# A change to a kernel

A Trainium2 kernel in raw Bass. Each change is traced through the code before it is run; then its result is given, and at the end why.

## The inputs

From the reference program:

~~~python
D_MODEL = 2048
BATCH = 1
SEQ = 256
DEPTH = 1
DEC_BATCH = 1
DEC_SEQ = 1024
PAST_LEN = 512
GRID_W = 64
NA_HEADS = 16
HEAD_DIM = 64
NA_WIDTH = NA_HEADS * HEAD_DIM
POOL_WINDOWS = (2, 4, 8, 16)
N_POOL = len(POOL_WINDOWS)
POOL_WIDTH = D_MODEL // 2
POOL_GROUP = POOL_WIDTH // N_POOL
MIX_WIDTH = NA_WIDTH + POOL_WIDTH
IN_WIDTH = 3 * NA_WIDTH + POOL_WIDTH
NA_MAX_ROWS = 8
NA_COLS = 16
Q_BLOCK_ROWS_MAX = 8
Q_BLOCK_COLS = 16
CTX_Q_BLOCK = 128
N_EXPERTS = 16
EC_CAPACITY_FACTOR = 2
D_EXPERT = 1024
N_MOD = 6
RMS_EPS = 1e-6
NEG_INF = -1e30
kernel_name = "hybrid_na_pool_ec_diffusion_step"
_drawn_inputs = setup_inputs
def setup_inputs(seed: int = 0) -> dict:
    key = jax.random.key(seed)
    ks = jax.random.split(key, 20)
    nrm = lambda k, shape, s: jax.random.normal(k, shape, jnp.float32) * s
    return {
        'x_prompt': nrm(ks[0], (BATCH, SEQ, D_MODEL), 1.0),
        'x_sample': nrm(ks[1], (DEC_BATCH, DEC_SEQ, D_MODEL), 1.0),
        'cache_k': nrm(ks[2], (DEC_BATCH, DEPTH, PAST_LEN, NA_HEADS, HEAD_DIM), 1.0),
        'cache_v': nrm(ks[3], (DEC_BATCH, DEPTH, PAST_LEN, NA_HEADS, HEAD_DIM), 1.0),
        'c': nrm(ks[4], (DEC_BATCH, D_MODEL), 1.0),
        'c_ctx': nrm(ks[5], (D_MODEL,), 1.0),
        'w_mod': nrm(ks[6], (DEPTH, D_MODEL, N_MOD * D_MODEL), D_MODEL ** -0.5),
        'b_mod': nrm(ks[7], (DEPTH, N_MOD * D_MODEL), 0.02),
        'norm_mix': 1.0 + nrm(ks[8], (DEPTH, D_MODEL), 0.02),
        'norm_ffn': 1.0 + nrm(ks[9], (DEPTH, D_MODEL), 0.02),
        'w_in': nrm(ks[10], (DEPTH, D_MODEL, IN_WIDTH), D_MODEL ** -0.5),
        'rpb': nrm(ks[11], (DEPTH, NA_HEADS, 2 * NA_MAX_ROWS - 1, 2 * NA_COLS - 1), 0.1),
        'w_pool': nrm(ks[12], (DEPTH, N_POOL, POOL_GROUP, POOL_GROUP), POOL_GROUP ** -0.5),
        'pool_scale': 1.0 + nrm(ks[13], (DEPTH, POOL_WIDTH), 0.1),
        'w_out': nrm(ks[14], (DEPTH, MIX_WIDTH, D_MODEL), MIX_WIDTH ** -0.5),
        'w_router': nrm(ks[15], (DEPTH, D_MODEL, N_EXPERTS), D_MODEL ** -0.5),
        'w_gate': nrm(ks[16], (DEPTH, N_EXPERTS, D_MODEL, D_EXPERT), D_MODEL ** -0.5),
        'w_up': nrm(ks[17], (DEPTH, N_EXPERTS, D_MODEL, D_EXPERT), D_MODEL ** -0.5),
        'w_down': nrm(ks[18], (DEPTH, N_EXPERTS, D_EXPERT, D_MODEL), D_EXPERT ** -0.5),
        'norm_final': 1.0 + nrm(ks[19], (D_MODEL,), 0.02),
    }
def setup_inputs(seed=0):
    import zlib
    import numpy as np
    out = dict(_drawn_inputs(seed))
    spreads = {}
    factors = {'norm_mix': 2.837,
     'rpb': 8.0,
     'norm_final': 8.427,
     'cache_k': 8.0,
     'cache_v': 8.0,
     'norm_ffn': 4.887}
    for name, (base, spread) in spreads.items():
        noise = np.random.default_rng([zlib.crc32(name.encode()), seed]).standard_normal(out[name].shape)
        drawn = base * np.exp(spread * noise) if base else spread * noise
        out[name] = __import__('jax').numpy.asarray(drawn.astype(out[name].dtype))
    for name, factor in factors.items():
        out[name] = (out[name] * factor).astype(out[name].dtype)
    return out
~~~

## The kernel

This version passes the check below. Parts that the changes do not touch are left out, as marked.

~~~python
from contextlib import ExitStack
import numpy as np
import concourse.bass as bass
from concourse import mybir
ACT = mybir.ActivationFunctionType
ALU = mybir.AluOpType
AX = mybir.AxisListType
F32 = mybir.dt.float32
F32R = mybir.dt.float32r
U32 = mybir.dt.uint32
ds = bass.ds
P = 128
D = 2048
KD = D // P
LAT, CTX = 1024, 256
TOK = LAT + CTX
PAST = 512
H, DH = 16, 64
# ... lines 19 to 27 left out
E = 16
FE = 1024
KF = FE // P
CAP_L, CAP_C = 2 * LAT // E, 2 * CTX // E
CAP = CAP_L + CAP_C
EPS = 1e-6
# ... lines 34 to 36 left out
TPG = GT // P
CH = 4096
CW = CH // KD
# ... lines 40 to 46 left out
def block_diffusion_step(nc, xcat, condT, bmodT, normmT, normfT, nfin, poolsT, w_mod, w_in, wpool,
                         w_out, wrT, w_gate, w_up, w_down, kcT, vcache, biasE, masks, invcnt, identity,
                         y_prompt, y_sample, new_k, new_v):
    projT = nc.dram_tensor("projT", [IN_W, TOK], F32, kind="Internal").ap()
    mixhi_d = nc.dram_tensor("mixhi", [MIX_W, TOK], F32, kind="Internal").ap()
    mixlo_d = nc.dram_tensor("mixlo", [MIX_W, TOK], F32, kind="Internal").ap()
    mean_d = nc.dram_tensor("window_mean_less_u", [2 * (D - NA_W), TOK], F32, kind="Internal").ap()
    wp_d = nc.dram_tensor("w_pool_by_block", [D - NA_W, 2, P], F32, kind="Internal").ap()
    y_d = nc.dram_tensor("y_resid", [TOK, D], F32, kind="Internal").ap()
    xn_d = nc.dram_tensor("x_ffn_normed", [TOK, D], F32, kind="Internal").ap()
    with ExitStack() as top:
        def sem(name):
            return top.enter_context(nc.semaphore(name))
        def sb(name, shape, dt=F32):
            return top.enter_context(nc.sbuf_tensor(name, shape, dt))
        ps = top.enter_context(nc.psum_tensor("ps", [P, 8, 512], F32))
        ident = sb("ident", [P, P])
        modT = sb("modT", [P, 96, 2])
# ... lines 65 to 70 left out
        addT = sb("addT", [P, 2, KD])
        with nc.sbuf_tensor("xT", [P, KD, TOK], F32, side="right") as xT:
            mod_first(nc, sem, locals(), xT)
            input_projection(nc, sem, locals(), xT)
        attention(nc, sem, locals())
        output_projection(nc, sem, locals())
        with ExitStack() as route:
            top_route = route
            idxL = route.enter_context(nc.sbuf_tensor("idxL", [P, E + 1], U32))
# ... lines 80 to 85 stand in the diff
def w_chunk(w, col, width=CW):
    return w[:, ds(col, width)].rearrange("(k p) n -> p k n", p=P)
def mod_first(nc, sem, v, xT):
    ps, ident, modT, bmod, cT, nmT, mulT, addT, ones = (
        v[n] for n in ("ps", "ident", "modT", "bmod", "cT", "nmT", "mulT", "addT", "ones"))
    xcat = v["xcat"]
    NT = TOK // P
    NG = 4
    SL = 2 * D // CW // NG
    MB = CW // P
# ... lines 96 to 100 left out
    consts_in = sem("m_consts_in")
# ... lines 102 to 115 left out
    with ExitStack() as ctx:
        def sb(name, shape, dt=F32):
            return ctx.enter_context(nc.sbuf_tensor(name, shape, dt))
        raw = sb("m_raw", [P, SL, KD, CW])
# ... lines 120 to 122 left out
        junk = sb("m_junk", [P, D])
        stat = sb("m_stat", [P, 2, 2])
# ... lines 125 to 146 left out
        def _(act):
            def square(t):
                act.wait_ge(x_in[t % XS], 16 * (t // XS + 1))
                if t >= 2:
                    act.wait_ge(x_scaled, t - 1)
                nc.scalar.activation(junk[:], xt[:, t % XS, :], ACT.Square, accum_out=stat[:, t % 2, 0:1]
                                     ).then_inc(x_square, 1)
                act.wait_ge(x_rms, 3 * t + 1)
                nc.scalar.activation(stat[:, t % 2, 1:2], stat[:, t % 2, 0:1], ACT.Sqrt).then_inc(x_rms, 1)
# ... lines 156 to 218 left out
        def _(dve):
            nc.vector.memset(ones[:], 1.0)
            dve.wait_ge(cond_ready, 1)
            def scale_tile(t):
                st = stat[:, t % 2, :]
                dve.wait_ge(x_square, t + 1)
                nc.vector.tensor_scalar(st[:, 0:1], st[:, 0:1], 1.0 / D, EPS, ALU.mult, ALU.add).then_inc(x_rms, 1)
                dve.wait_ge(x_rms, 3 * t + 2)
                nc.vector.reciprocal(st[:, 0:1], st[:, 1:2]).then_inc(x_rms, 1)
                dve.wait_ge(x_rms, 3 * t + 3)
                nc.vector.tensor_scalar(xt[:, t % XS, :], xt[:, t % XS, :], st[:, 0:1], None, ALU.mult
                                        ).then_inc(x_scaled, 1)
# ... lines 231 to 256 left out
def input_projection(nc, sem, v, xT):
    ps, modT, bmod, cT, mulT, addT = (v[n] for n in ("ps", "modT", "bmod", "cT", "mulT", "addT"))
    projT, w_in, w_mod, ones = v["projT"], v["w_in"], v["w_mod"], v["ones"]
    NCH = IN_W // CW
    NQ = 4
    KQ = KD // NQ
    RING = 2
    MB0 = 2 * KD
    THIRDS = ((0, 512), (512, 512), (1024, 256))
# ... lines 266 to 269 left out
    w_loaded = [sem(f"p_w_loaded{s}") for s in range(RING)]
    w_hi_made = sem("p_w_hi_made")
    w_lo_made = sem("p_w_lo_made")
    piece_used = sem("p_piece_used")
# ... lines 274 to 280 left out
    with ExitStack() as ctx:
        def sb(name, shape, dt=F32):
            return ctx.enter_context(nc.sbuf_tensor(name, shape, dt))
# ... lines 284 to 286 left out
        raw = sb("p_raw", [P, RING, KQ, CW])
# ... lines 288 to 456 left out
def attention(nc, sem, v):
    ps, ident, projT, mean_d, wp_d = (v[n] for n in ("ps", "ident", "projT", "mean_d", "wp_d"))
# ... lines 459 to 462 left out
    CB = CTX // P
# ... lines 464 to 507 left out
    THIRDS = ((0, 512), (512, 512), (1024, 256))
# ... lines 509 to 520 left out
    with ExitStack() as ctx:
        def sb(name, shape, dt=F32):
            return ctx.enter_context(nc.sbuf_tensor(name, shape, dt))
# ... lines 524 to 536 left out
        V = sb("V", [P, 4, 4, P])
# ... lines 538 to 544 left out
        st = sb("a_st", [P, 4, 8])
        inv = sb("inv", [P, TOK])
# ... lines 547 to 549 left out
        mean = sb("a_mean", [P, 2, TOK])
# ... lines 551 to 558 left out
        def rows(section, j, first=0, n=TOK):
# ... lines 560 to 921 left out
        def _(pe):
# ... lines 923 to 991 left out
            def batch(j, n, pool=False):
# ... lines 993 to 995 left out
                if n < 4:
                    pe.wait_ge(v_laid, j * 4 + (n + 1))
                    tiles = [vL[:, n, rg * P:rg * P + P] for rg in range(4)]
                else:
                    pe.wait_ge(kx_in, j * 16 + 16)
                    tiles = [kx[:, b * P:b * P + P] for b in range(CB)]
# ... lines 1002 to 1027 left out
def output_projection(nc, sem, v):
    ps, ident, modT = v["ps"], v["ident"], v["modT"]
    xcat, w_out, y_d, mixhi_d, mixlo_d = (v[n] for n in ("xcat", "w_out", "y_d", "mixhi_d", "mixlo_d"))
    NCH = D // CW
    NP = 4
    SLOTS = 2 * NP
    gate_turned = sem("o_gate_turned")
    gate_read = sem("o_gate_read")
    mix_in = [sem(f"o_mix_in{q}") for q in range(4)]
    w_loaded = [sem(f"o_w_loaded{s}") for s in range(2)]
    w_hi_made = sem("o_w_hi_made")
    w_lo_made = sem("o_w_lo_made")
    piece_used = sem("o_piece_used")
# ... lines 1041 to 1045 left out
    with nc.sbuf_tensor("gate_row", [P, 2, D], F32) as gate_row:
        with ExitStack() as ctx:
            def sb(name, shape, dt=F32):
                return ctx.enter_context(nc.sbuf_tensor(name, shape, dt))
            mhi = sb("mhi", [P, KD, GT], F32R)
            mlo = sb("mlo", [P, KD, GT], F32R)
            raw = sb("o_raw", [P, 2, CH])
# ... lines 1053 to 1055 left out
            tmp = sb("o_tmp", [P, 2, CW])
# ... lines 1057 to 1065 left out
            def _(sp):
                def load_w(g, n, s):
                    sp.wait_ge(w_lo_made, g * (NCH * NP) + n * NP + NP)
                    sp.dma_start(slot(raw, s), w_chunk(w_out, n * CW)).then_inc(w_loaded[s], 16)
# ... lines 1070 to 1116 left out
            def _(dve):
# ... lines 1118 to 1132 left out
                def add_tile(g, n, t, s):
                    at = g * (NCH * TPG) + n * TPG + t
# ... lines 1135 to 1161 left out
            def _(pe):
                for c in range(2):
                    for b in range(4):
# ... lines 1165 to 1167 left out
                        for k in range(4):
                            col = modT[:, 32 + 4 * b + k, c:c + 1].broadcast_to([P, P])
# ... lines 1170 to 1181 left out
                def piece_there(g, i, s, q):
                    pe.wait_ge(w_lo_made, g * (NCH * NP) + i * (2 * NP) + (s * NP + q + 1 + SLOTS))
                def by_rows(g, i, s):
                    for k in range(KD):
# ... lines 1186 to 1194 left out
                        if k % 4 == 3 and k < KD - 1:
                            last.then_inc(piece_used, 1)
                def by_tiles(g, i, s):
                    for t in range(TPG):
                        free_bank(g, i, s, t)
                        for k in range(KD):
# ... lines 1201 to 1203 left out
                            if t == TPG - 1 and k % 4 == 3 and k < KD - 1:
                                last.then_inc(piece_used, 1)
                        last.then_inc(tile_done, 1)
                with pe.Fori(0, 2) as g:
                    by_rows(g, 0, 0)
                    by_tiles(g, 0, 1)
                    with pe.Fori(1, NCH // 2) as i:
                        for s in range(2):
# ... lines 1212 to 1411 stand in the diff
def experts(nc, sem, v):
    ps, ident, modT, mulT, addT = (v[n] for n in ("ps", "ident", "modT", "mulT", "addT"))
    y_d, xn_d, idxL, idxC, gL, gC = (v[n] for n in ("y_d", "xn_d", "idxL", "idxC", "gL", "gC"))
    NUP = 2 * FE // CW
    DW = CH // KF
    ND = D // DW
    NCH = NUP + ND
    NP = 4
    EP = NCH * NP
    SLOTS = 2 * NP
    NGR = 6
# ... lines 1423 to 1437 stand in the diff
    sum_read = sem("e_sum_read")
    sum_copied = sem("e_sum_copied")
    silu_made = sem("e_silu_made")
    h_made = sem("e_h_made")
    h_hi = sem("e_h_hi")
    h_lo = sem("e_h_lo")
    ys_made = sem("e_ys_made")
    affinity_set = sem("e_affinity_set")
    scattered = sem("e_scattered")
    ctx_low_copied = sem("e_ctx_low_copied")
    ctx_summed = sem("e_ctx_summed")
# ... lines 1449 to 1456 stand in the diff
        xg_c = sb("e_xg_c", [CAP_C, D])
        xs = sb("e_xs", [P, KD, 2 * CAP], F32R)
        tmp = sb("e_tmp", [P, XB, 3, CAP])
        gsum = sb("e_gsum", [P, 2, CAP])
        usum = sb("e_usum", [P, 2, CAP])
        gact = sb("e_gact", [P, 2, CAP])
        hf = sb("e_hf", [P, 2, CAP])
        h = sb("e_h", [P, KF, 2 * CAP], F32R)
        ys_l = sb("e_ys_l", [P, D])
        ys_c = sb("e_ys_c", [CAP_C, D])
        ctx_low = sb("e_ctx_low", [CAP_C, 2, DW])
        ctx_sum = sb("e_ctx_sum", [CAP_C, 2, DW])
        index_l = sb("e_index_l", [P, 1], U32)
        index_c = sb("e_index_c", [CAP_C, 1], U32)
        carried = sb("e_carried", [P, 1])
        aff_l = sb("e_aff_l", [P, 1])
        aff_c = sb("e_aff_c", [CAP_C, 1])
        block = ctx.enter_context(nc.Block())
        def piece(t, c, q):
            if c % NCH < NUP:
                b, half = divmod(q, 2)
                return t[:, c % 2, :].rearrange("p (k n) -> p k n", k=KD)[:, half * 8:half * 8 + 8, b * P:b * P + P]
            return t[:, c % 2, q * 1024:q * 1024 + 1024].rearrange("p (k n) -> p k n", k=8)
        @block.sync
# ... lines 1481 to 1496 stand in the diff
                nc.gpsimd.tensor_copy(index_l[:], idxL[:, ds(e, 1)]).then_inc(index_set, 1)
                nc.gpsimd.tensor_copy(index_c[:], idxC[0:CAP_C, ds(e, 1)]).then_inc(index_set, 1)
            def carry_waits():
                nc.gpsimd.tensor_tensor(carried[:], ident[:, 0:1], ident[:, 0:1], ALU.add)
            def gather():
                nc.gpsimd.indirect_dma_start(xg_l[:], None, xn_d, bass.IndirectOffsetOnAxis(index_l[:, 0:1], 0)
                                             ).then_inc(gathered, 16)
                nc.gpsimd.indirect_dma_start(xg_c[:], None, xn_d, bass.IndirectOffsetOnAxis(index_c[:, 0:1], 0)
                                             ).then_inc(gathered, 16)
            def add_to_y(e, indices_set):
# ... lines 1507 to 1510 left out
                for rows, index in ((ys_l, index_l), (ys_c, index_c)):
                    nc.gpsimd.indirect_dma_start(y_d, bass.IndirectOffsetOnAxis(index[:, 0:1], 0), rows[:], None,
                                                 compute_op=ALU.add).then_inc(scattered, 16)
# ... lines 1514 to 1530 left out
        def _(act):
# ... lines 1532 to 1568 left out
            def expert(e, last=False):
                for c in range(NCH):
# ... lines 1571 to 1588 left out
                    if c in (NUP + 1, NUP + 2) and not last:
                        modulate_xs(e + 1, TURNS[c - NUP - 1])
                        xs_high(e + 1, TURNS[c - NUP - 1])
                copy_ctx_low(e, ND - 1)
            make_hi(0, 0, range(NP))
            for groups in TURNS:
                modulate_xs(0, groups)
                xs_high(0, groups)
            with act.Fori(0, E - 1) as e:
                expert(e)
            expert(E - 1, True)
        @block.vector
# ... lines 1601 to 1610 stand in the diff
                    nc.vector.tensor_tensor(piece(wlo, c, q), piece(raw, c, q), piece(whi, c, q).bitcast(F32),
                                            ALU.subtract).then_inc(w_lo_made, 1)
            def build_xs(n, groups):
                for r in groups:
                    k0, k1 = GROUPS[r]
                    dve.wait_ge(xs_hi, n * NGR + r + 1)
                    nc.vector.tensor_tensor(xs[:, k0:k1, CAP:2 * CAP], tmp[:, r % XB, 0:k1 - k0, :],
                                            xs[:, k0:k1, 0:CAP].bitcast(F32), ALU.subtract).then_inc(xs_made, 1)
            def add_halves(e, j, what, b):
                bank = 2 * what + b
                dve.wait_ge(piece_used, e * EP + (2 * j + what) * NP + 2 * b + 2 + SLOTS)
                if what and j:
                    dve.wait_ge(h_made, e * KF + 2 * (j - 1) + b + 1 + AHEAD)
                elif what:
                    dve.wait_ge(h_made, e * KF + AHEAD)
                out = (gsum, usum)[what][:, b, :]
                nc.vector.tensor_copy(out, ps[:, bank, CAP:2 * CAP]).then_inc(sum_copied, 1)
                dve.wait_ge(sum_copied, e * (2 * NUP) + 4 * j + bank + 1)
                nc.vector.tensor_tensor(out, out, ps[:, bank, 0:CAP], ALU.add).then_inc(sum_read, 1)
            def multiply(e, j, b):
                dve.wait_ge(silu_made, e * KF + 2 * j + b + 1)
                dve.wait_ge(sum_read, e * (2 * NUP) + 4 * j + 2 + b + 1 + AHEAD)
                nc.vector.tensor_tensor(hf[:, b, :], gact[:, b, :], usum[:, b, :], ALU.mult).then_inc(h_made, 1)
            def h_low(e, j, b):
                dve.wait_ge(h_hi, e * KF + 2 * j + b + 1)
# ... lines 1636 to 1638 left out
                nc.vector.tensor_tensor(h[:, 2 * j + b, CAP + CAP_C:2 * CAP], full[:, 0:CAP_L], hi[:, 0:CAP_L],
                                        ALU.subtract).then_inc(h_lo, 1)
            def scale_ys(e, d):
                dve.wait_ge(piece_used, e * EP + (NUP + d) * NP + NP + SLOTS)
                cols = slice(d * DW, d * DW + DW)
                bank = 4 + (d % 2) * 2
# ... lines 1645 to 1654 left out
            def expert(e, last=False):
                for c in range(NCH):
# ... lines 1657 to 1668 left out
                    elif c == NUP:
                        h_low(e, KF // 2 - 1, 1)
                        dve.wait_ge(scattered, e * 32 + FIRST)
                        nc.vector.tensor_copy(aff_l[:], gL[:, ds(e, 1)]).then_inc(affinity_set, 1)
                        nc.vector.tensor_copy(aff_c[:], gC[0:CAP_C, ds(e, 1)]).then_inc(affinity_set, 1)
# ... lines 1674 to 1684 left out
                            multiply(e, j, 1)
                    elif c in (NUP + 1, NUP + 2) and not last:
                        build_xs(e + 1, TURNS[c - NUP - 1])
                scale_ys(e, ND - 1)
            make_lo(0, 0, range(NP))
            build_xs(0, range(NGR))
            with dve.Fori(0, E - 1) as e:
                expert(e)
# ... lines 1693 to 1706 stand in the diff
                    k0, k1 = GROUPS[r]
                    if r >= XB:
                        pe.wait_ge(xs_modulated, n * NGR + (r - XB + 1))
                    elif banks_free is not None and r == 0:
                        pe.wait_ge(sum_read, banks_free + AHEAD)
                    for k in range(k0, k1):
                        at = (k - k0) * CAP
                        nc.tensor.transpose(ps[:, r % XB, at:at + CAP_L], xg_l[:, k * P:k * P + P], ident[:])
                    for k in range(k0, k1):
                        at = (k - k0) * CAP
                        last = nc.tensor.transpose(ps[:, r % XB, at + CAP_L:at + CAP], xg_c[:, k * P:k * P + P],
                                                   ident[0:CAP_C, 0:CAP_C])
                    last.then_inc(xs_turned, 1)
            def expert(e, last_expert=False):
                for c in range(NCH):
                    s = c % 2
                    done = e * EP + c * NP + SLOTS
                    if c < NUP:
                        j = c // 2
                        if c == 0:
                            pe.wait_ge(xs_made, e * NGR + NGR)
                            pe.wait_ge(sum_read, e * (2 * NUP) + AHEAD)
                        for b in range(2):
                            bank = ps[:, 2 * s + b, :]
                            if j:
                                pe.wait_ge(sum_read, e * (2 * NUP) + 4 * (j - 1) + 2 * s + b + 1 + AHEAD)
                            for k in range(KD):
                                if k % 8 == 0:
                                    pe.wait_ge(w_lo_made, done + 2 * b + k // 8 + 1)
                                at = k * CW + b * P
# ... lines 1737 to 1741 left out
                                if k % 8 == 7:
                                    last.then_inc(piece_used, 1)
                    else:
# ... lines 1745 to 1747 left out
                        for k in range(KF):
                            if d == 0:
                                pe.wait_ge(h_lo, e * KF + k + 1)
                            if k % 2 == 0:
                                pe.wait_ge(w_lo_made, done + k // 2 + 1)
                            wh, wl = (w[:, s, k * DW:k * DW + DW] for w in (whi, wlo))
                            hh, hl = h[:, k, 0:CAP_L], h[:, k, CAP + CAP_C:2 * CAP]
                            for i, (x, w) in enumerate(((hh, wh), (hh, wl), (hl, wh))):
                                nc.tensor.matmul(bl, x, w, start=(k == 0 and i == 0), stop=(k == KF - 1 and i == 2))
                            parts = [(h[:, k, CAP_L:CAP + CAP_C], wh, 2 * CAP_C), (h[:, k, CAP_L:CAP], wl, CAP_C)]
                            for x, w, rows in parts if k < KF - 1 else parts[::-1]:
                                last = nc.tensor.matmul(bc[0:rows, :], x, w, start=(k == 0 and w is wh),
                                                        stop=(k == KF - 1 and w is wh))
                            if k % 2 == 1:
                                last.then_inc(piece_used, 1)
# ... lines 1763 to 1769 stand in the diff
def final_norm(nc, sem, v):
    y_d, nfin = v["y_d"], v["nfin"]
    NT = TOK // P
    SL = 3
    gain_in = sem("f_gain_in")
    y_in = [sem(f"f_y_in{s}") for s in range(SL)]
    y_square = sem("f_y_square")
    y_rms = sem("f_y_rms")
    y_made = sem("f_y_made")
    stored = [sem(f"f_stored{s}") for s in range(SL)]
    with ExitStack() as ctx:
        def sb(name, shape, dt=F32):
            return ctx.enter_context(nc.sbuf_tensor(name, shape, dt))
        gain = sb("f_gain", [P, D])
        yt = sb("f_yt", [P, SL, D])
        out = sb("f_out", [P, SL, D])
        junk = sb("f_junk", [P, 2, D])
        stat = sb("f_stat", [P, 2, 2])
        block = ctx.enter_context(nc.Block())
        @block.sync
        def _(sp):
            for t in range(NT):
                if t >= SL:
                    sp.wait_ge(y_made, t - SL + 1)
                sp.dma_start(yt[:, t % SL, :], y_d[t * P:t * P + P, :]).then_inc(y_in[t % SL], 16)
                if t == 0:
                    sp.dma_start(gain[:], nfin.broadcast_to([P, D])).then_inc(gain_in, 16)
# ... lines 1797 to 1815 left out
        def _(dve):
            dve.wait_ge(gain_in, 16)
            for t in range(NT):
                st = stat[:, t % 2, :]
# ... lines 1820 to 1899 left out
~~~

## The check

Each version is built for the chip and then run in the instruction-level simulator with its race detector on. The run must end, and the outputs must be finite and agree with the reference within bounds. A version can fail by a data race, a semaphore race, a deadlock, NaN or inf, wrong values, a read of memory that it has not written, or a refusal by the build. The simulator fills memory that was never written with NaN and refuses most reads of bytes that still belong to an earlier tile.

## Change 1, to the kernel above

~~~diff
--- before.py
+++ after.py
@@ -80,6 +80,9 @@
             idxC = route.enter_context(nc.sbuf_tensor("idxC", [P, E + 1], U32))
             gL = route.enter_context(nc.sbuf_tensor("gL", [P, E], F32))
             gC = route.enter_context(nc.sbuf_tensor("gC", [P, E], F32))
+            gate_row = route.enter_context(nc.sbuf_tensor("e_gate_row", [P, 2, D], F32))
+            raw = route.enter_context(nc.sbuf_tensor("e_raw", [P, 2, CH], F32))
+            w_loaded = [sem(f"e_w_loaded{s}") for s in range(2)]
             router(nc, sem, locals())
             experts(nc, sem, locals())
         final_norm(nc, sem, locals())
@@ -1212,200 +1215,264 @@
                             by_tiles(g, i, s)
 def router(nc, sem, v):
     ps, ident, modT, nfT, mulT, addT = (v[n] for n in ("ps", "ident", "modT", "nfT", "mulT", "addT"))
-    y_d, xn_d = v["y_d"], v["xn_d"]
+    y_d, xn_d, gate_row, raw, w_loaded = (v[n] for n in ("y_d", "xn_d", "gate_row", "raw", "w_loaded"))
     NT = TOK // P
+    HALF = LAT // 2
+    FT = NT // 2
+    ROWS3 = 96
     consts_in = sem("r_consts_in")
     consts_made = sem("r_consts_made")
-    y_in = [sem(f"r_y_in{s}") for s in range(2)]
+    y_in = [sem(f"r_y_in{s}") for s in range(NT // 2)]
     y_square = sem("r_y_square")
-    y_rms = sem("r_y_rms")
-    y_scaled = sem("r_y_scaled")
+    rms_step = sem("r_rms_step")
+    early_scaled = sem("r_early_scaled")
+    late_scaled = sem("r_late_scaled")
     y_turned = sem("r_y_turned")
-    turned_read = sem("r_turned_read")
+    front_read = sem("r_front_read")
+    back_read = sem("r_back_read")
     logits_done = sem("r_logits_done")
-    logits_read = sem("r_logits_read")
-    xn_stored = [sem(f"r_xn_stored{s}") for s in range(2)]
-    logits_turned = sem("r_logits_turned")
+    xn_stored = sem("r_xn_stored")
     soft_step = sem("r_soft_step")
-    exps_made = sem("r_exps_made")
     aff_turned = sem("r_aff_turned")
-    aff_read = sem("r_aff_read")
+    bank_copied = sem("r_bank_copied")
+    gate_turned = sem("r_gate_turned")
+    gate_read = sem("r_gate_read")
     pick_step = sem("r_pick_step")
+    merge_step = sem("r_merge_step")
     slots_turned = sem("r_slots_turned")
-    PICKS_C = 3 * (CAP_C // 8) + 2
-    PICKS = PICKS_C + 3 * (CAP_L // 8) + 2
     with ExitStack() as ctx:
         def sb(name, shape, dt=F32):
             return ctx.enter_context(nc.sbuf_tensor(name, shape, dt))
-        yt = sb("r_yt", [P, 2, D])
+        yt = sb("r_yt", [P, NT, D])
         yT = sb("r_yT", [P, 2, D])
-        junk = sb("r_junk", [P, 2, D])
-        stat = sb("r_stat", [P, 2, 2])
+        junk = sb("r_junk", [P, D])
+        sums = sb("r_sums", [P, NT])
+        mean = sb("r_mean", [P, NT])
+        root = sb("r_root", [P, NT])
+        rinv = sb("r_rinv", [P, NT])
         wr = sb("r_wr", [P, KD, E])
         wrm = sb("r_wrm", [P, 2, KD, E])
-        shift_l = sb("r_shift_logits", [E, 2])
-        logitsT = sb("r_logitsT", [E, TOK])
+        shift = sb("r_shift", [P, 2, E])
         soft = sb("r_soft", [P, NT, E])
         red = sb("r_red", [P, NT])
         inv = sb("r_inv", [P, NT])
-        affL = sb("r_affL", [E, LAT])
-        affC = sb("r_affC", [E, CTX])
+        byhalf = sb("r_byhalf", [P, HALF // P, ROWS3])
+        aff = sb("r_aff", [ROWS3, HALF])
+        top = sb("r_top", [ROWS3, CAP_L])
+        place = sb("r_place", [ROWS3, CAP_L], U32)
+        num = sb("r_num", [ROWS3, CAP_L])
+        topB = sb("r_topB", [E, CAP_L])
+        numB = sb("r_numB", [E, CAP_L])
+        first = sb("r_first", [E, CAP_L])
         topL = sb("r_topL", [E, CAP_L])
+        numL = sb("r_numL", [E, CAP_L])
         topC = sb("r_topC", [E, CAP_C])
-        placeL = sb("r_placeL", [E, CAP_L], U32)
-        placeC = sb("r_placeC", [E, CAP_C], U32)
-        numL = sb("r_numL", [E, CAP_L])
         numC = sb("r_numC", [E, CAP_C])
         block = ctx.enter_context(nc.Block())
         cond = [1 if t * P >= LAT else 0 for t in range(NT)]
+        lg = ps[:, 6, 0:NT * E].rearrange("p (t e) -> p t e", e=E)
         @block.sync
         def _(sp):
             sp.dma_start(wr[:], v["wrT"]).then_inc(consts_in, 16)
             for t in range(NT):
-                if t >= 2:
-                    sp.wait_ge(xn_stored[t % 2], 16 * (t // 2))
-                    sp.wait_ge(y_turned, 4 * (t - 1))
-                sp.dma_start(yt[:, t % 2, :], y_d[t * P:t * P + P, :]).then_inc(y_in[t % 2], 16)
+                if t >= FT:
+                    sp.wait_ge(y_in[t - FT], 16)
+                sp.dma_start(yt[:, t, :], y_d[t * P:t * P + P, :]).then_inc(y_in[t % FT], 16)
+            for c, name in enumerate(("w_gate", "w_up")):
+                sp.dma_start(raw[:, c, :].rearrange("p (k n) -> p k n", k=KD),
+                             v[name][0:1, :, 0:CW].rearrange("a (k p) n -> p (a k) n", p=P)
+                             ).then_inc(w_loaded[c], 16)
         @block.gpsimd
         def _(pool):
             for t in range(NT):
-                pool.wait_ge(y_scaled, t + 1)
-                pool.dma_start(xn_d[t * P:t * P + P, :], yt[:, t % 2, :]).then_inc(xn_stored[t % 2], 16)
-            for s in range(2):
-                pool.wait_ge(xn_stored[s], 16 * (NT // 2))
+                if t < FT:
+                    pool.wait_ge(early_scaled, t + 1)
+                else:
+                    pool.wait_ge(late_scaled, t - FT + 1)
+                pool.dma_start(xn_d[t * P:t * P + P, :], yt[:, t, :]).then_inc(xn_stored, 16)
+            pool.wait_ge(xn_stored, 16 * NT)
         @block.scalar
         def _(act):
             def square(t):
-                act.wait_ge(y_in[t % 2], 16 * (t // 2 + 1))
-                if t >= 2:
-                    act.wait_ge(y_rms, 3 * (t - 1))
-                nc.scalar.activation(junk[:, t % 2, :], yt[:, t % 2, :], ACT.Square, accum_out=stat[:, t % 2, 0:1]
-                                     ).then_inc(y_square, 1)
-                act.wait_ge(y_rms, 3 * t + 1)
-                nc.scalar.activation(stat[:, t % 2, 1:2], stat[:, t % 2, 0:1], ACT.Sqrt).then_inc(y_rms, 1)
-            square(0)
-            for t in range(NT):
-                if t + 1 < NT:
-                    square(t + 1)
-                for b in range(4):
+                act.wait_ge(y_in[t % FT], 16 * (t // FT + 1))
+                if t:
+                    act.wait_ge(y_square, t)
+                nc.scalar.activation(junk[:], yt[:, t, :], ACT.Square, accum_out=sums[:, t:t + 1]).then_inc(y_square, 1)
+            def front(t):
+                for b in range(2):
                     act.wait_ge(y_turned, 4 * t + b + 1)
                     if t >= 2 and b == 0:
-                        act.wait_ge(logits_done, t - 1)
+                        act.wait_ge(logits_done, t)
                     nc.scalar.activation(yT[:, t % 2, 512 * b:512 * b + 512], ps[:, b, :], ACT.Copy
-                                         ).then_inc(turned_read, 1)
-            act.wait_ge(soft_step, 2)
-            nc.scalar.activation(soft[:], soft[:], ACT.Exp).then_inc(exps_made, 1)
+                                         ).then_inc(front_read, 1)
+            def roots(half):
+                act.wait_ge(rms_step, 3 * half + 1)
+                f = slice(half * FT, half * FT + FT)
+                nc.scalar.activation(root[:, f], mean[:, f], ACT.Sqrt).then_inc(rms_step, 1)
+            for t in range(NT):
+                square(t)
+                front(t)
+                if t == FT:
+                    roots(0)
+            roots(1)
+            act.wait_ge(soft_step, 4)
+            nc.scalar.activation(soft[:], soft[:], ACT.Exp).then_inc(soft_step, 1)
+            act.wait_ge(rms_step, 6)
+            for t in range(FT, NT):
+                act.wait_ge(y_turned, 4 * t + 4)
+                nc.scalar.activation(yt[:, t, :], yt[:, t, :], ACT.Copy, scale=rinv[:, t:t + 1]).then_inc(late_scaled, 1)
+            for c in range(2):
+                for b in range(4):
+                    act.wait_ge(gate_turned, 4 * c + b + 1)
+                    nc.scalar.activation(gate_row[:, c, 512 * b:512 * b + 512], ps[:, b, :], ACT.Copy
+                                         ).then_inc(gate_read, 1)
         @block.tensor
         def _(pe):
-            pe.wait_ge(consts_made, 6)
-            for k in range(KD):
-                last = nc.tensor.matmul(ps[0:E, 6, 0:2], wr[:, k, :], addT[:, :, k], start=(k == 0),
-                                        stop=(k == KD - 1))
+            pe.wait_ge(consts_in, 16)
+            pe.wait_ge(consts_made, 4)
+            for c in range(2):
+                for k in range(KD):
+                    last = nc.tensor.matmul(ps[:, 7, c * E:c * E + E], addT[:, c, k:k + 1].broadcast_to([P, P]),
+                                            wr[:, k, :], start=(k == 0), stop=(k == KD - 1))
             last.then_inc(logits_done, 1)
             def logits(t):
-                pe.wait_ge(turned_read, 4 * t + 4)
-                if t >= 2:
-                    pe.wait_ge(logits_read, t)
+                pe.wait_ge(front_read, 2 * t + 2)
+                pe.wait_ge(back_read, 2 * t + 2)
+                if t == 0:
+                    pe.wait_ge(consts_made, 7)
                 for k in range(KD):
-                    last = nc.tensor.matmul(ps[0:E, 4 + t % 2, 0:P], wrm[:, cond[t], k, :],
-                                            yT[:, t % 2, k * P:k * P + P], start=(k == 0), stop=(k == KD - 1))
+                    last = nc.tensor.matmul(lg[:, t, :], yT[:, t % 2, k * P:k * P + P], wrm[:, cond[t], k, :],
+                                            start=(k == 0), stop=(k == KD - 1))
                 last.then_inc(logits_done, 1)
             for t in range(NT):
-                pe.wait_ge(y_scaled, t + 1)
+                pe.wait_ge(y_in[t % FT], 16 * (t // FT + 1))
                 for b in range(4):
                     if t:
-                        pe.wait_ge(turned_read, 4 * (t - 1) + b + 1)
+                        pe.wait_ge(front_read if b < 2 else back_read, 2 * (t - 1) + b % 2 + 1)
                     for k in range(4 * b, 4 * b + 4):
                         last = nc.tensor.transpose(ps[:, b, (k % 4) * P:(k % 4) * P + P],
-                                                   yt[:, t % 2, k * P:k * P + P], ident[:])
+                                                   yt[:, t, k * P:k * P + P], ident[:])
                     last.then_inc(y_turned, 1)
                 if t:
                     logits(t - 1)
             logits(NT - 1)
-            pe.wait_ge(logits_read, NT + 1)
-            for t in range(NT):
-                last = nc.tensor.transpose(ps[:, 7, t * E:t * E + E], logitsT[:, t * P:t * P + P], ident[0:E, 0:E])
-            last.then_inc(logits_turned, 1)
-            pe.wait_ge(soft_step, 5)
-            for b, tiles in enumerate(((0, 4), (4, 8), (8, 10))):
-                for t in range(*tiles):
-                    last = nc.tensor.transpose(ps[0:E, b, (t - tiles[0]) * P:(t - tiles[0] + 1) * P], soft[:, t, :],
-                                               ident[:])
-                last.then_inc(aff_turned, 1)
-            for n, (src, size) in enumerate(((topC, CAP_C), (numC, CAP_C), (topL, CAP_L), (numL, CAP_L))):
-                if n % 2 == 0:
-                    pe.wait_ge(pick_step, PICKS_C if n == 0 else PICKS)
-                nc.tensor.transpose(ps[0:size, 4 + n // 2, (n % 2) * E:(n % 2) * E + E], src[:], ident[0:E, 0:E]
-                                    ).then_inc(slots_turned, 1)
+            pe.wait_ge(soft_step, 10)
+            for j in range(HALF // P):
+                last = nc.tensor.transpose(ps[0:ROWS3, 4, j * P:j * P + P], byhalf[:, j, :], ident[:])
+            last.then_inc(aff_turned, 1)
+            for c in range(2):
+                for b in range(4):
+                    if c:
+                        pe.wait_ge(gate_read, b + 1)
+                    for k in range(4):
+                        col = modT[:, 5 * KD + 4 * b + k, c:c + 1].broadcast_to([P, P])
+                        last = nc.tensor.matmul(ps[:, b, k * P:k * P + P], col, ident[:], start=True, stop=True)
+                    last.then_inc(gate_turned, 1)
+            for n, (step, src, size) in enumerate(((5, topC, CAP_C), (5, numC, CAP_C), (9, topL, CAP_L),
+                                                   (9, numL, CAP_L))):
+                pe.wait_ge(merge_step, step)
+                nc.tensor.transpose(ps[0:size, 5 + n // 2 * 2, n % 2 * E:n % 2 * E + E], src[:], ident[0:E, 0:E]).then_inc(slots_turned, 1)
         @block.vector
         def _(dve):
             for c in range(2):
                 nc.vector.scalar_tensor_tensor(out=mulT[:, c, :], in0=modT[:, 4 * KD:5 * KD, c], scalar=1.0,
                                                in1=nfT[:], op0=ALU.add, op1=ALU.mult).then_inc(consts_made, 1)
                 nc.vector.tensor_copy(addT[:, c, :], modT[:, 3 * KD:4 * KD, c]).then_inc(consts_made, 1)
+            nc.vector.memset(byhalf[:], -1.0).then_inc(consts_made, 1)
             dve.wait_ge(consts_in, 16)
-            dve.wait_ge(consts_made, 4)
+            dve.wait_ge(consts_made, 5)
             for c in range(2):
                 nc.vector.tensor_tensor(wrm[:, c], wr[:], mulT[:, c, :].unsqueeze(2).broadcast_to([P, KD, E]),
                                         ALU.mult).then_inc(consts_made, 1)
-            def scale_tile(t):
-                st = stat[:, t % 2, :]
-                dve.wait_ge(y_square, t + 1)
-                nc.vector.tensor_scalar(st[:, 0:1], st[:, 0:1], 1.0 / D, EPS, ALU.mult, ALU.add).then_inc(y_rms, 1)
-                dve.wait_ge(y_rms, 3 * t + 2)
-                nc.vector.reciprocal(st[:, 0:1], st[:, 1:2]).then_inc(y_rms, 1)
-                dve.wait_ge(y_rms, 3 * t + 3)
-                nc.vector.tensor_scalar(yt[:, t % 2, :], yt[:, t % 2, :], st[:, 0:1], None, ALU.mult
-                                        ).then_inc(y_scaled, 1)
-            def add_shift(t):
-                dve.wait_ge(logits_done, t + 2)
-                nc.vector.tensor_scalar(logitsT[:, t * P:t * P + P], ps[0:E, 4 + t % 2, 0:P],
-                                        shift_l[:, cond[t]:cond[t] + 1], None, ALU.add).then_inc(logits_read, 1)
-            scale_tile(0)
             dve.wait_ge(logits_done, 1)
-            nc.vector.tensor_copy(shift_l[:], ps[0:E, 6, 0:2]).then_inc(logits_read, 1)
-            dve.wait_ge(logits_read, 1)
-            for t in range(1, NT):
-                scale_tile(t)
-                add_shift(t - 1)
-            add_shift(NT - 1)
-            lt = ps[:, 7, 0:NT * E].rearrange("p (t e) -> p t e", e=E)
-            dve.wait_ge(logits_turned, 1)
-            nc.vector.tensor_reduce(red[:], lt, AX.X, ALU.max).then_inc(soft_step, 1)
+            nc.vector.tensor_copy(shift[:].rearrange("p c e -> p (c e)"), ps[:, 7, 0:2 * E]).then_inc(bank_copied, 1)
+            def back(t):
+                for b in range(2, 4):
+                    dve.wait_ge(y_turned, 4 * t + b + 1)
+                    if t >= 2 and b == 2:
+                        dve.wait_ge(logits_done, t)
+                    nc.vector.tensor_copy(yT[:, t % 2, 512 * b:512 * b + 512], ps[:, b, :]).then_inc(back_read, 1)
+            def means(half):
+                f = slice(half * FT, half * FT + FT)
+                dve.wait_ge(y_square, half * FT + FT)
+                nc.vector.tensor_scalar(mean[:, f], sums[:, f], 1.0 / D, EPS, ALU.mult, ALU.add).then_inc(rms_step, 1)
+            def inverses(half):
+                f = slice(half * FT, half * FT + FT)
+                dve.wait_ge(rms_step, 3 * half + 2)
+                nc.vector.reciprocal(rinv[:, f], root[:, f]).then_inc(rms_step, 1)
+            def scale_early(t):
+                dve.wait_ge(rms_step, 3)
+                nc.vector.tensor_scalar(yt[:, t, :], yt[:, t, :], rinv[:, t:t + 1], None, ALU.mult
+                                        ).then_inc(early_scaled, 1)
+            for t in range(NT):
+                back(t)
+                if t == FT:
+                    means(0)
+                if t == FT + 1:
+                    inverses(0)
+                    scale_early(0)
+                    scale_early(1)
+                if t == FT + 2:
+                    scale_early(2)
+                    scale_early(3)
+                if t == FT + 3:
+                    scale_early(4)
+            means(1)
+            inverses(1)
+            dve.wait_ge(rms_step, 6)
+            dve.wait_ge(bank_copied, 1)
+            dve.wait_ge(logits_done, NT + 1)
+            nc.vector.tensor_tensor(soft[:], lg, rinv[:].unsqueeze(2).broadcast_to([P, NT, E]), ALU.mult
+                                    ).then_inc(soft_step, 1)
             dve.wait_ge(soft_step, 1)
-            nc.vector.tensor_tensor(soft[:], lt, red[:].unsqueeze(2).broadcast_to([P, NT, E]), ALU.subtract
+            for c, tiles in enumerate((slice(0, LAT // P), slice(LAT // P, NT))):
+                n = tiles.stop - tiles.start
+                last = nc.vector.tensor_tensor(soft[:, tiles, :], soft[:, tiles, :],
+                                               shift[:, c:c + 1, :].broadcast_to([P, n, E]), ALU.add)
+            last.then_inc(soft_step, 1)
+            dve.wait_ge(soft_step, 2)
+            nc.vector.tensor_reduce(red[:], soft[:], AX.X, ALU.max).then_inc(soft_step, 1)
+            dve.wait_ge(soft_step, 3)
+            nc.vector.tensor_tensor(soft[:], soft[:], red[:].unsqueeze(2).broadcast_to([P, NT, E]), ALU.subtract
                                     ).then_inc(soft_step, 1)
-            dve.wait_ge(exps_made, 1)
+            dve.wait_ge(soft_step, 5)
             nc.vector.tensor_reduce(red[:], soft[:], AX.X, ALU.add).then_inc(soft_step, 1)
-            dve.wait_ge(soft_step, 3)
+            dve.wait_ge(soft_step, 6)
             nc.vector.reciprocal(inv[:], red[:]).then_inc(soft_step, 1)
-            dve.wait_ge(soft_step, 4)
-            nc.vector.tensor_tensor(soft[:], soft[:], inv[:].unsqueeze(2).broadcast_to([P, NT, E]), ALU.mult
-                                    ).then_inc(soft_step, 1)
-            dve.wait_ge(aff_turned, 3)
-            nc.vector.tensor_copy(affC[:], ps[0:E, 2, 0:CTX]).then_inc(aff_read, 1)
-            for b in range(2):
-                nc.vector.tensor_copy(affL[:, 512 * b:512 * b + 512], ps[0:E, b, :]).then_inc(aff_read, 1)
-            dve.wait_ge(aff_read, 3)
-            done = 0
-            for aff, top, place, num, first, cap in ((affC, topC, placeC, numC, LAT, CAP_C),
-                                                     (affL, topL, placeL, numL, 0, CAP_L)):
-                for r in range(0, cap, 8):
-                    if r:
-                        dve.wait_ge(pick_step, done)
-                    nc.vector.max(top[:, r:r + 8], aff[:]).then_inc(pick_step, 1)
-                    dve.wait_ge(pick_step, done + 1)
-                    nc.vector.max_index(place[:, r:r + 8], top[:, r:r + 8], aff[:]).then_inc(pick_step, 1)
-                    dve.wait_ge(pick_step, done + 2)
-                    nc.vector.match_replace(aff[:], top[:, r:r + 8], aff[:], -1.0).then_inc(pick_step, 1)
-                    done += 3
-                nc.vector.tensor_copy(num[:], place[:]).then_inc(pick_step, 1)
-                dve.wait_ge(pick_step, done + 1)
-                nc.vector.tensor_scalar(num[:], num[:], float(first), None, ALU.add).then_inc(pick_step, 1)
-                done += 2
-                dve.wait_ge(pick_step, done)
-            for size, bank, gates, idx in ((CAP_C, 4, v["gC"], v["idxC"]), (CAP_L, 5, v["gL"], v["idxL"])):
-                dve.wait_ge(slots_turned, 2 * (bank - 3))
+            dve.wait_ge(soft_step, 7)
+            for a, t0, n in ((0, 0, 4), (32, 4, 4), (64, 8, 2)):
+                nc.vector.tensor_tensor(byhalf[:, 0:n, a:a + E], soft[:, t0:t0 + n, :],
+                                        inv[:, t0:t0 + n].unsqueeze(2).broadcast_to([P, n, E]), ALU.mult
+                                        ).then_inc(soft_step, 1)
+            dve.wait_ge(aff_turned, 1)
+            nc.vector.tensor_copy(aff[:], ps[0:ROWS3, 4, :]).then_inc(bank_copied, 1)
+            dve.wait_ge(bank_copied, 2)
+            for r in range(CAP_L // 8):
+                at = slice(8 * r, 8 * r + 8)
+                if r:
+                    dve.wait_ge(pick_step, 3 * r)
+                nc.vector.max(top[:, at], aff[:]).then_inc(pick_step, 1)
+                dve.wait_ge(pick_step, 3 * r + 1)
+                nc.vector.max_index(place[:, at], top[:, at], aff[:]).then_inc(pick_step, 1)
+                dve.wait_ge(pick_step, 3 * r + 2)
+                nc.vector.match_replace(aff[:], top[:, at], aff[:], -1.0).then_inc(pick_step, 1)
+            dve.wait_ge(pick_step, 3 * (CAP_L // 8))
+            nc.vector.tensor_copy(num[:], place[:]).then_inc(merge_step, 1)
+            nc.vector.tensor_copy(topC[:], top[64:64 + E, 0:CAP_C]).then_inc(merge_step, 1)
+            nc.vector.tensor_copy(topB[:], top[32:32 + E, ::-1]).then_inc(merge_step, 1)
+            dve.wait_ge(merge_step, 3)
+            nc.vector.tensor_scalar(numB[:], num[32:32 + E, ::-1], float(HALF), None, ALU.add).then_inc(merge_step, 1)
+            nc.vector.tensor_scalar(numC[:], num[64:64 + E, 0:CAP_C], float(LAT), None, ALU.add).then_inc(merge_step, 1)
+            nc.vector.tensor_tensor(first[:], top[0:E, :], topB[:], ALU.is_ge).then_inc(merge_step, 1)
+            nc.vector.tensor_tensor(topL[:], top[0:E, :], topB[:], ALU.max)
+            dve.wait_ge(merge_step, 6)
+            nc.vector.tensor_tensor(numL[:], num[0:E, :], numB[:], ALU.subtract).then_inc(merge_step, 1)
+            dve.wait_ge(merge_step, 7)
+            nc.vector.tensor_tensor(numL[:], numL[:], first[:], ALU.mult).then_inc(merge_step, 1)
+            dve.wait_ge(merge_step, 8)
+            nc.vector.tensor_tensor(numL[:], numL[:], numB[:], ALU.add).then_inc(merge_step, 1)
+            for size, bank, gates, idx in ((CAP_C, 5, v["gC"], v["idxC"]), (CAP_L, 7, v["gL"], v["idxL"])):
+                dve.wait_ge(slots_turned, bank - 3)
                 nc.vector.tensor_copy(gates[0:size, :], ps[0:size, bank, 0:E])
                 nc.vector.tensor_copy(idx[0:size, 0:E], ps[0:size, bank, E:2 * E])
                 nc.vector.tensor_copy(idx[0:size, E:E + 1], ps[0:size, bank, 2 * E - 1:2 * E])
@@ -1423,15 +1490,13 @@
     XB = 4
     TURNS = (range(0, XB), range(XB, NGR))
     GROUPS = [(3 * r, min(3 * r + 3, KD)) for r in range(NGR)]
-    gate_turned = sem("e_gate_turned")
-    gate_read = sem("e_gate_read")
     index_set = sem("e_index_set")
     gathered = sem("e_gathered")
     xs_turned = sem("e_xs_turned")
     xs_modulated = sem("e_xs_modulated")
     xs_hi = sem("e_xs_hi")
     xs_made = sem("e_xs_made")
-    w_loaded = [sem(f"e_w_loaded{s}") for s in range(2)]
+    gate_row, raw, w_loaded = (v[n] for n in ("gate_row", "raw", "w_loaded"))
     w_hi_made = sem("e_w_hi_made")
     w_lo_made = sem("e_w_lo_made")
     piece_used = sem("e_piece_used")
@@ -1449,8 +1514,6 @@
     with ExitStack() as ctx:
         def sb(name, shape, dt=F32):
             return ctx.enter_context(nc.sbuf_tensor(name, shape, dt))
-        gate_row = sb("e_gate_row", [P, 2, D])
-        raw = sb("e_raw", [P, 2, CH])
         whi = sb("e_whi", [P, 2, CH], F32R)
         wlo = sb("e_wlo", [P, 2, CH], F32R)
         xg_l = sb("e_xg_l", [P, D])
@@ -1481,16 +1544,20 @@
         def _(sp):
             for s in (h_made, sum_read, ys_made):
                 sp.sem_inc(s, AHEAD)
-            with sp.Fori(0, E) as e:
+            def load_w(e, c):
+                if c < NUP:
+                    w, col, kb, width = v["w_up" if c % 2 else "w_gate"], (c // 2) * CW, KD, CW
+                else:
+                    w, col, kb, width = v["w_down"], (c - NUP) * DW, KF, DW
+                sp.wait_ge(w_lo_made, e * EP + c * NP + NP)
+                sp.dma_start(raw[:, c % 2, :].rearrange("p (k n) -> p k n", k=kb),
+                             w[ds(e, 1), :, col:col + width].rearrange("a (k p) n -> p (a k) n", p=P)
+                             ).then_inc(w_loaded[c % 2], 16)
+            for c in range(2, NCH):
+                load_w(0, c)
+            with sp.Fori(1, E) as e:
                 for c in range(NCH):
-                    if c < NUP:
-                        w, col, kb, width = v["w_up" if c % 2 else "w_gate"], (c // 2) * CW, KD, CW
-                    else:
-                        w, col, kb, width = v["w_down"], (c - NUP) * DW, KF, DW
-                    sp.wait_ge(w_lo_made, e * EP + c * NP + NP)
-                    sp.dma_start(raw[:, c % 2, :].rearrange("p (k n) -> p k n", k=kb),
-                                 w[ds(e, 1), :, col:col + width].rearrange("a (k p) n -> p (a k) n", p=P)
-                                 ).then_inc(w_loaded[c % 2], 16)
+                    load_w(e, c)
         @block.gpsimd
         def _(pool):
             def set_index(e):
@@ -1601,10 +1668,6 @@
         def _(dve):
             nc.vector.memset(tmp[:, 0, 0, :], 0.0).then_inc(piece_used, SLOTS)
             nc.vector.memset(tmp[:, 0, 1, :], 0.0).then_inc(w_lo_made, SLOTS)
-            for c in range(2):
-                for b in range(4):
-                    dve.wait_ge(gate_turned, 4 * c + b + 1)
-                    nc.vector.tensor_copy(gate_row[:, c, 512 * b:512 * b + 512], ps[:, 4 + b, :]).then_inc(gate_read, 1)
             def make_lo(e, c, pieces):
                 for q in pieces:
                     dve.wait_ge(w_hi_made, e * EP + c * NP + (q + 1))
@@ -1693,14 +1756,6 @@
             expert(E - 1, True)
         @block.tensor
         def _(pe):
-            for c in range(2):
-                for b in range(4):
-                    if c:
-                        pe.wait_ge(gate_read, b + 1)
-                    for k in range(4):
-                        col = modT[:, 5 * KD + 4 * b + k, c:c + 1].broadcast_to([P, P])
-                        last = nc.tensor.matmul(ps[:, 4 + b, k * P:k * P + P], col, ident[:], start=True, stop=True)
-                    last.then_inc(gate_turned, 1)
             def turn_xs(n, groups, banks_free):
                 pe.wait_ge(gathered, n * 32 + 32)
                 for r in groups:
@@ -1763,7 +1818,6 @@
                         if d < 2 and not last_expert:
                             turn_xs(e + 1, TURNS[d], (e + 1) * (2 * NUP))
             turn_xs(0, range(NGR), None)
-            pe.wait_ge(gate_read, 8)
             with pe.Fori(0, E - 1) as e:
                 expert(e)
             expert(E - 1, True)
~~~

### Trace

1. The diff, hunk by hunk.
 - Top level: `gate_row`, `raw` and `w_loaded` are allocated before `router`.
 - `router` semaphores: `y_in` has five entries; `rms_step`, `early_scaled`, `late_scaled`, `front_read`, `back_read`, `bank_copied`, `gate_turned`, `gate_read` and `merge_step` are new.
 - `router` buffers: `yt` holds ten tiles; `byhalf`, `aff` [96,512], `top`, `place`, `num` and merge buffers are new.
 - sync and gpsimd: tile loads, two early loads into `raw`, stores to `xn_d`.
 - scalar: squares, reads of banks 0-1, roots, Exp, late scaling, gate copies.
 - tensor: shift in bank 7, logits in bank 6, affinities in bank 4, gates in banks 0-3, slots in banks 5 and 7.
 - vector: reads of banks 2-3, softmax, picks of both halves at once, merge.
 - `experts`: the allocations of `gate_row` and `raw`, the first two loads and the gate block (vector and tensor parts, `pe.wait_ge(gate_read, 8)`) are removed.

2. Space. Router buffers: `yt` 81920 B, `yT` 16384, `junk` 8192, `wr`+`wrm` 3072, `byhalf` 1536, `aff` 2048, `soft` 640, the rest about 5 KB: near 119 KB. With `gate_row` 16384 and `raw` 32768 the sum is about 168 KB plus small constants, far below 208 KiB. In `experts` the two tensors only move. Closed.

3. Tile loads. For t=5 sync waits `y_in[0]` >= 16 before reusing it, and users wait 16*(t//5+1), so t=9 waits 32 on `y_in[4]`. No two loads share a semaphore in flight. Closed.

4. Transpose ring. Tile t=0: `y_turned` reaches 4; ACT takes banks 0-1 at 1, 2 and DVE banks 2-3 at 3, 4. Tile 1 bank 2 waits `back_read` 2*0+0+1 = 1. At t=2 the copies wait `logits_done` 2, which is shift plus `logits(0)`, the reader of `yT` slot 0. At t=9 they wait 9, which is `logits(7)`. Each bank is refilled only after its reader. Closed.

5. Could `rms_step` deadlock at t=5? ACT runs `front(5)`, then `roots(0)` waits 1. DVE runs `back(5)`, then `means(0)` needs `y_square` 5, already passed. PE tile 6 needs `front_read` 12 and `back_read` 12, both reached before `roots(0)` and `means(0)`. The chain 1..6 alternates DVE, ACT, DVE twice. It runs.

6. In-place scaling. `scale_early(0)` follows `back(6)`, so the transposes of tiles 0-4 are done; `rms_step` 3 implies five squares. Late tiles wait `y_turned` 4t+4 and `rms_step` 6. `scale=rinv[:, t:t+1]` is a [128,1] pointer scale, which the Trainium skill's ScalarE page allows. Pool stores wait `early_scaled` 1..5, then `late_scaled` 1..5, and finally 160. Closed.

7. Logits. `lg[:, t, :]` is token by expert; multiplying by `rinv`, then adding `shift`, is the former normalised product plus shift. Bank 7 holds two groups one after the other; a later `start` clears bits, not data (the Trainium skill's PSUM page). `consts_made` counts 4, 5 after `byhalf`, and 7 after `wrm`, matching the waits. `soft_step` goes 1, 2, 3, 4, 5 (ACT), 6, 7, 10. Closed.

8. Picks and merge. `byhalf` columns 0, 32 and 64 hold tiles 0-3, 4-7 and 8-9; the rest is -1.0 from the memset, so no NaN reaches `aff`. Two descending lists of 128: `max(a[i], b[127-i])` selects the top 128 as a set. `numL` = (num-numB)*first+numB is exact. Context takes 32 of 256 values above -1. The reads at partitions 32 and 64 are single-input ops; the two-input ops all start at partition 0. `merge_step` 5 covers `topC` and `numC`; 9 covers `topL`, whose own op has no increment but precedes three DVE ops in the FIFO. Slot banks are 5, 5, 7, 7, read at `slots_turned` 2 and 4. Whether `::-1` builds is not shown by a printed line; the hardware takes steps of -1.

9. Gates. PE reached `front_read` 20 and `back_read` 20 in `logits(9)`, so banks 0-3 are free. Bank b for c=1 waits `gate_read` b+1. `gate_row` is complete in ACT's stream before `router` ends, like `idxL` there.

10. Early weights. Router issues e=0 c=0 and c=1, one +16 on each `w_loaded`; sync then starts at c=2 with `w_lo_made` >= 12 = 8 + 4. Counts agree with the former loop, and `Fori(1, E)` continues at 48+4.

11. Waits lost with removed code in `experts`. DVE still begins with `nc.vector.memset(tmp[:, 0, 0, :], 0.0).then_inc(piece_used, SLOTS)` and `nc.vector.memset(tmp[:, 0, 1, :], 0.0).then_inc(w_lo_made, SLOTS)`. These are writes into `tmp` slot 0. ACT runs `modulate_xs(0, groups)` and `xs_high`; `build_xs` then subtracts the high part from `tmp[:, r % XB, 0:k1 - k0, :]`, so the modulated values of group r=0 go into `tmp[:, 0, 0:3, :]`. What orders the second memset before that write?

12. Before the change there were two paths. First, sync waited `w_lo_made` >= 4 for c=0, so `w_loaded[0]` implied the second memset. Second, DVE's gate copies came after both memsets, and PE's `pe.wait_ge(gate_read, b + 1)` came before `turn_xs(0, ...)`, so `xs_turned` implied both memsets. Both are gone: the c=0 load is issued in `router` with no `w_lo_made` wait, and PE enters `turn_xs(0, range(NGR), None)` waiting only `gathered` >= 32, a gather that hangs on `index_set` from gpsimd.

13. Is there another path? `make_lo` writes `wlo` waiting only on `w_hi_made`, so `make_hi` must carry the `piece_used` wait; that orders the first memset. `piece_used` is incremented by the first memset, so it says nothing of the second, which follows it in the queue. `xs_made` comes from DVE only after `xs_hi`, too late for r=0. Context line `pe.wait_ge(xs_modulated, ...)` applies at r >= 4. The body of `modulate_xs` is left out; no printed line gives ACT a `w_lo_made` wait before r=0.

14. The consequence: DVE's write of `tmp[:, 0, 1, :]` and ACT's write of the same 160 columns have no ordering. By time the memset is very likely over first, since ACT makes four pieces and the gather takes microseconds; so values should survive, and only a detector that judges by ordering reports it.

15. Remaining places. The scalar stream in `experts` is otherwise unchanged; `gate_row` needs no semaphore there, and banks 4-7 no longer hold gates, so losing `gate_read` 8 is harmless for PSUM.

16. Weighing. Router counts, banks and arithmetic close. The one open fault is the unordered pair on `tmp` slot 0, exposed by removing both the gate block and the c=0 load's wait. It would be met at the start of `experts`. The reversed slice ranks lower. The forecast is a data race, with doubt resting on the left-out ACT lines.

Verdict before the run: it fails with a data race (chance of passing: 36 in 100).

### Result

The version failed with a data race.

~~~text
RaceCondition: Single-core race (core 0)
WRITE(e_tmp) without proper synchronization with prior op WRITE(e_tmp) which is DVE instruction #2762, but this WRITE is only synchronized with DVE instructions through #2761.
Prior Instruction I-10015 : DVE Memset out=[dt.float32@e_tmp_set+160:[[1920, 128], [1, 160]]] mode=Const constant=0  update:S[e_w_lo_made]+=8
Current Instruction I-9466 : ACT Activation out=[dt.float32@e_tmp_set+160:[[1920, 128], [1, 128]]] in=[dt.float32@ps_set+160:[[4096, 128], [1, 128]], dt.float32@addT_set+1:[[32, 128], [1, 1]], dt.float32@mulT_set+1:[[32, 128], [1, 1]], 0] func=ActivationFunctionType.Identity 
~~~

## Trying a fix

Steps 11 to 14 found it: DVE #2762 is the second memset, `w_lo_made` += 8 at `e_tmp` offset 160; ACT, synchronized only through #2761, writes 128 columns there for k = 1. ACT must count `w_lo_made` before its first `tmp` write; one wait leaves the early loads alone.

~~~diff
--- before.py
+++ after.py
@@ -1658,4 +1658,5 @@
                         xs_high(e + 1, TURNS[c - NUP - 1])
                 copy_ctx_low(e, ND - 1)
+            act.wait_ge(w_lo_made, SLOTS)
             make_hi(0, 0, range(NP))
             for groups in TURNS:
~~~

The second memset alone raises `w_lo_made` to 8, and it waits for nothing, so the new wait ends and orders both memsets before every ACT write of `tmp`. Later increments come from `make_lo`, behind ACT's own `w_hi_made`, hence after the wait: no semaphore race or cycle. No space is added. The doubt left is a later fault in the experts, or wrong values from the merged picks, which the stopped run never compared. Chance of passing: 86 in 100.

The patched version passed the check.

The run confirms that one ACT wait on `w_lo_made` removes the race, and the version then meets the check's bounds; it was not run on a chip. The patch cures the fault. It orders slightly more than the race needs: `make_hi(0, 0, range(NP))` now also waits for the second memset. "ACT must count `w_lo_made`" is too strong: with the `w_lo_made` memset issued first, ACT's existing order after the `piece_used` memset should cover both; that order was not run.

## Why change 1 failed

The deciding rule comes from the race report: two engines' writes to the same bytes need an ordering.

The passing kernel had two protections for these lines: sync's c=0 load waited for `w_lo_made` before raising `w_loaded[0]`, and PE's gate block, fed by DVE copies after both memsets, stood before `turn_xs`.

On a chip, nothing orders the pair, but four `make_hi` pieces and a gather come before the ACT write, so harm is improbable; not run.

The trace in hindsight. Steps 11 to 13 decided it, and they hold. Step 13 rested on left-out lines, the bodies of `make_hi` and `modulate_xs`; the message settles that doubt, since it shows the ACT write not ordered after the second memset. Step 8's doubt whether `::-1` builds is settled for the build and simulator, because the patched version passes and its patch adds only one ACT wait. Step 14 gives ACT's write 160 columns; the instruction in the message writes only the first 128 of them. Step 14's estimate that values would survive is not run.

To carry over. When start-up loads or copies move to an earlier block, list every ordering that their waits gave, including those after dummy writes used only to raise semaphores. Check that the first real access to each dummy write's target from another engine is still ordered after that write, directly or through a chain of waits.
